# A change to a kernel

A Trainium2 kernel in raw Bass. Each change is traced through the code before it is run; then its result is given, and at the end why.

## The inputs

From the reference program:

~~~python
D_MODEL = 1024
BATCH = 1
SEQ = 256
DEPTH = 1
DEC_BATCH = 8
DEC_SEQ = 4
PAST_LEN = 2048
PAGE_SIZE = 128
POOL_WINDOWS = (2, 4, 8, 16)
POOL_GROUPS = len(POOL_WINDOWS)
POOL_GROUP_DIM = 128
POOL_DIM = POOL_GROUPS * POOL_GROUP_DIM
POOL_BUF = max(POOL_WINDOWS) - 1
N_HEADS = 8
HEAD_DK = 128
HEAD_DV = 128
QK_DIM = N_HEADS * HEAD_DK
V_DIM = N_HEADS * HEAD_DV
CONV_WIDTH = 4
CONV_DIM = 2 * QK_DIM + V_DIM
DELTA_CHUNK = 64
N_GROUPS = 4
EXPERTS_PER_GROUP = 8
N_EXPERTS = N_GROUPS * EXPERTS_PER_GROUP
TOP_K = 2
D_EXPERT = 256
IN_DIM = POOL_DIM + CONV_DIM + 2 * N_HEADS + V_DIM + 2 * D_MODEL
SPLITS = [int(s) for s in np.cumsum([POOL_DIM, CONV_DIM, N_HEADS, N_HEADS, V_DIM, D_MODEL])]
EPS = 1e-6
kernel_name = 'hybrid_pool_gdn_hmoe_step'
_drawn_inputs = setup_inputs
def setup_inputs(seed: int = 0) -> dict:
    key = jax.random.key(seed)
    ks = jax.random.split(key, 28)
    f32 = jnp.float32
    L = DEPTH
    def nrm(k, shape, scale):
        return jax.random.normal(k, shape, f32) * scale
    dt = jax.random.uniform(ks[11], (L, N_HEADS), f32, 0.001, 0.1)
    return {
        'x_prompt': nrm(ks[0], (BATCH, SEQ, D_MODEL), 1.0),
        'x_sample': nrm(ks[1], (DEC_BATCH, DEC_SEQ, D_MODEL), 1.0),
        'cache_pool': nrm(ks[2], (L, DEC_BATCH, POOL_BUF, POOL_DIM), 1.0),
        'cache_conv': nrm(ks[3], (L, DEC_BATCH, CONV_WIDTH - 1, CONV_DIM), 1.0),
        'state_delta': nrm(ks[4], (L, DEC_BATCH, N_HEADS, HEAD_DK, HEAD_DV), 0.3),
        'norm1_w': 1.0 + nrm(ks[5], (L, D_MODEL), 0.02),
        'w_in': nrm(ks[6], (L, D_MODEL, IN_DIM), D_MODEL ** -0.5),
        'w_pool': nrm(ks[7], (L, POOL_GROUPS, POOL_GROUP_DIM, POOL_GROUP_DIM), POOL_GROUP_DIM ** -0.5),
        'pool_scale': 1.0 + nrm(ks[8], (L, POOL_DIM), 0.1),
        'w_conv': nrm(ks[9], (L, CONV_WIDTH, CONV_DIM), CONV_WIDTH ** -0.5),
        'a_log': jnp.log(jax.random.uniform(ks[10], (L, N_HEADS), f32, 1.0, 16.0)),
        'dt_bias': jnp.log(jnp.expm1(dt)),
        'o_norm_w': 1.0 + nrm(ks[12], (L, HEAD_DV), 0.02),
        'w_branch_pool': nrm(ks[13], (L, POOL_DIM, D_MODEL), POOL_DIM ** -0.5),
        'w_branch_delta': nrm(ks[14], (L, V_DIM, D_MODEL), V_DIM ** -0.5),
        'w_out': nrm(ks[15], (L, D_MODEL, D_MODEL), D_MODEL ** -0.5),
        'norm2_w': 1.0 + nrm(ks[16], (L, D_MODEL), 0.02),
        'w_router_group': nrm(ks[17], (L, D_MODEL, N_GROUPS), D_MODEL ** -0.5),
        'b_router_group': nrm(ks[18], (L, N_GROUPS), 0.01),
        'w_router_expert': nrm(ks[19], (L, D_MODEL, N_GROUPS, EXPERTS_PER_GROUP), D_MODEL ** -0.5),
        'b_router_expert': nrm(ks[20], (L, N_GROUPS, EXPERTS_PER_GROUP), 0.01),
        'w_gate': nrm(ks[21], (L, N_EXPERTS, D_MODEL, D_EXPERT), D_MODEL ** -0.5),
        'w_up': nrm(ks[22], (L, N_EXPERTS, D_MODEL, D_EXPERT), D_MODEL ** -0.5),
        'w_down': nrm(ks[23], (L, N_EXPERTS, D_EXPERT, D_MODEL), D_EXPERT ** -0.5),
        'final_norm_w': 1.0 + nrm(ks[24], (D_MODEL,), 0.02),
    }
def setup_inputs(seed=0):
    import zlib
    import numpy as np
    out = dict(_drawn_inputs(seed))
    spreads = {}
    factors = {'b_router_expert': 5.374, 'final_norm_w': 2.856}
    for name, (base, spread) in spreads.items():
        noise = np.random.default_rng([zlib.crc32(name.encode()), seed]).standard_normal(out[name].shape)
        drawn = base * np.exp(spread * noise) if base else spread * noise
        out[name] = __import__('jax').numpy.asarray(drawn.astype(out[name].dtype))
    for name, factor in factors.items():
        out[name] = (out[name] * factor).astype(out[name].dtype)
    return out
~~~

## The kernel

This version passes the check below. Parts that the changes do not touch are left out, as marked.

~~~python
from contextlib import ExitStack
import concourse.bass as bass
from concourse import mybir
F32 = mybir.dt.float32
I32 = mybir.dt.int32
U32 = mybir.dt.uint32
ALU = mybir.AluOpType
ACT = mybir.ActivationFunctionType
AX = mybir.AxisListType
P = 128
D = 1024
KD = D // P
TP = 256
BD, TD = 8, 4
TS = BD * TD
T = TP + TS
TILES = [P, P, TS]
NT = len(TILES)
H = 8
DK = 128
NG = 4
PBUF = 15
CW = 4
NQKV = 3 * H
POOL_C, QKV_C = 0, NG * P
AB_C = QKV_C + NQKV * P
Z_C = AB_C + 2 * H
GATE_C = Z_C + H * P
NE, NGR, EPG = 32, 4, 8
FE = 256
QE = 4
CAP = P // QE
ROUNDS = -(-T // CAP)
QUADS = NE // QE
MORE_MAX = (ROUNDS - 1) * QUADS // 2
FAR = 1.0e6
LOW = -3.0e38
RW = 8 + NE
EPS = 1e-6
SLOT = 8 * 256
RA = 6
PROJ = ([QKV_C + P * c for c in range(NQKV)] + [POOL_C + P * g for g in range(NG)]
        + [Z_C + P * h for h in range(H)] + [GATE_C + P * m for m in range(2 * KD)])
N_V, N_POOL, N_Z, N_GATE, N_PROJ = 2 * H, NQKV, NQKV + NG, NQKV + NG + H, len(PROJ)
IN_ITEMS = N_PROJ // 2
BP_ITEMS, BD_ITEMS, WO_ITEMS = 2, 4, 4
A_ITEMS = IN_ITEMS + BP_ITEMS + BD_ITEMS + WO_ITEMS
ARENA = 50560
CE = CW - 1 + TP
EW = CE + BD * (CW - 1 + TD)
PE0 = PBUF + TP
EPW = PE0 + BD * (PBUF + TD)
NACC = EW - (CW - 1)
RAWC = CE - (CW - 1)
RAWN = EW - RAWC
LEAD_GATES = 9
Z_AHEAD = 2
GATE_AT = {2 * j: N_GATE + LEAD_GATES + j for j in range(2 * KD - LEAD_GATES)}
STATE_AT = {2 * h + 2: h for h in range(H)}
BP_AT = {2 * d + 2: d for d in range(KD)}
N_MASKED, HALF = 2 * H, P // 2
RTD_PREP_AT = 20
KDD_AT, RTD_AT, VND_AT, OD_AT, ODT_AT = 1, 3, 5, 7, 9
OSQ = [n + 1 + (H if n >= ODT_AT - 1 else 0) for n in range(2 * H)]
DIAG_AT = (N_GATE + 2) // 2 + RA - 1
EVEN_GATES, ODD_GATES = (8, 9, 11, 12), (2, 3, 4, 5)
UPS, DOWNS = (13, 14, 15, 6), (7, 10, 0, 1)
N_SLOTS = 16
WO_STEPS = [(2, None)] + [(t, j) for t in range(2) for j in range(WO_ITEMS)]
LAST_STEP = len(WO_STEPS) - 1
ORDER = (2, 0, 1)
LOGIT_BANK, RANK_BANK = {2: 6, 0: 7, 1: 6}, {2: 6, 0: 7, 1: 7}
ROW_BANK = (5, 6, 7, 2)
PIECES = [(0, 0), (1, 0), (0, 1), (1, 1), (2, None)]
NY = len(PIECES)
PEEL = 2
FIRST_TURNS, TURN = 1 + NT + 2, 1 + 2 + 1 + NT
def hybrid_step(nc, x_prompt, x_sample, cache_pool, cache_conv, state_delta, norm1_w, w_in, w_pool,
# ... lines 79 to 84 left out
    def dram(name, shape, dt=F32):
        return nc.dram_tensor(name, shape, dt, kind="Internal").ap()
    def image(name):
        flat = dram(name, (8 * (16 * 2 * H * P + 16),))
        blocks = flat.rearrange("(m r) -> m r", m=8)[:, 0:16 * 2 * H * P]
        return (flat[0:P * 2 * H * P].rearrange("(p n) -> p n", p=P),
                blocks.rearrange("m (j g i) -> m j g i", j=16, g=2 * H)[:, :, :, 0:16])
    a_image, a_blocks = image("a_image")
    x_image, x_blocks = image("x_image")
    with ExitStack() as ctx:
        def sb(name, shape, dt=F32):
            return ctx.enter_context(nc.sbuf_tensor(name, shape, dt))
        def sem(name):
            return ctx.enter_context(nc.semaphore(name))
        ps = [ctx.enter_context(nc.psum_tensor(f"ps{i}", [P, 512], F32)) for i in range(8)]
        arena = sb("arena", [P, ARENA])
        class Cut:
            def __init__(self, at):
                self.at = at
            def take(self, n, parts=P):
                self.at += n
                assert self.at <= ARENA, self.at
                return arena[0:parts, self.at - n:self.at]
        slots = [arena[:, SLOT * i:SLOT * (i + 1)] for i in range(2 * RA)]
        low = Cut(RA * SLOT)
        AT = low.take(2 * H * P).rearrange("p (g i) -> p g i", i=P)
        X = low.take(2 * H * P).rearrange("p (g i) -> p g i", i=P)
        XT = low.take(2 * H * P).rearrange("p (g i) -> p g i", i=P)
# ... lines 113 to 138 left out
        E = [high.take(EW) for _ in range(3)]
        EP = [high.take(EPW) for _ in range(2)]
        C = [high.take(NACC) for _ in range(2)]
        high.take(2 * T)
        sq_room = arena[:, RA * SLOT + 2 * 2 * H * P:RA * SLOT + 4 * 2 * H * P]
        SQ = [sq_room[:, T * j:T * (j + 1)] for j in range(8)]
# ... lines 145 to 157 left out
        RB = high.take(3 * TP).rearrange("p (r t) -> p r t", r=3)
# ... lines 159 to 184 left out
        Y = [RB[:, 0, :], RB[:, 1, :]]
        rbf = RB.rearrange("p r t -> p (r t)")
        R = [rbf[:, 0:P], rbf[:, P:2 * P]]
# ... lines 188 to 192 left out
        def scal(*dims):
            n = 1
            for d in dims:
                n *= d
            v = sc[:, scat[0]:scat[0] + n]
            scat[0] += n
            assert scat[0] <= 640
            if len(dims) == 2:
                v = v.rearrange("p (a b) -> p a b", a=dims[0])
            return v
# ... lines 203 to 231 left out
        G = b.take(NT * P).rearrange("p (n s) -> p n s", n=NT)
# ... lines 233 to 240 left out
        spots = h2T.rearrange("p k t -> p (k t)")[:, 0:4 * T].rearrange("p (r t) -> p r t", r=4)
# ... lines 242 to 266 left out
        def rcut(*dims):
            n = 1
            for d in dims:
                n *= d
            v = r[:, :, rcat[0]:rcat[0] + n]
            rcat[0] += n
            assert rcat[0] <= r.shape[2]
            return v.rearrange("p t (a b) -> p t a b", a=dims[0]) if len(dims) == 2 else v
# ... lines 275 to 283 left out
            def __missing__(self, n):
                self[n] = sem(n)
                return self[n]
        S = Sems()
        ring_in = [sem(f"ring_in{i}") for i in range(N_SLOTS)]
        def item_read(i):
            if i < IN_ITEMS:
                return S["proj"], 2 * i + 2
            i -= IN_ITEMS
            if i < BP_ITEMS:
                return S["bp_pe"], 4 * (i + 1)
            i -= BP_ITEMS
            if i < BD_ITEMS:
                return S["bd_pe"], 2 * (i + 1)
            return S["wo_pe"], len(WO_STEPS)
# ... lines 299 to 301 left out
        X_IN = {0: S["x_in"], 1: S["x_in1"], 2: S["x_in2"]}
        block = ctx.enter_context(nc.Block())
        @block.sync
        def _(sp):
# ... lines 306 to 342 left out
            def part_load(w, table, e, s):
                src = table[0, e] if isinstance(e, int) else table[0, bass.ds(e, 1)].rearrange("e a b -> (e a) b")
                a = src.shape[0] // P
                sp.dma_start(slots[s].rearrange("p (a n) -> p a n", a=a),
                             src.rearrange("(p a) n -> p a n", a=a)).then_inc(ring_in[s], 16)
            def gates(q, first, u):
                sp.wait_ge(S["m_gate"], q - 1)
                for e, s in enumerate(ODD_GATES if u else EVEN_GATES):
                    part_load(q, w_gate, first + e, s)
            def ups_downs(q, first):
                sp.wait_ge(S["m_up"], q)
                for e, s in enumerate(UPS):
                    part_load(q, w_up, first + e, s)
                sp.wait_ge(S["m_dn1"], q)
                for e, s in enumerate(DOWNS):
                    part_load(q, w_down, first + e, s)
# ... lines 359 to 377 left out
            def pair_loads(i, ahead):
                first, then = (i % (QUADS // 2)) * (2 * QE), (ahead % (QUADS // 2)) * (2 * QE)
                gates(2 * i + 2, then, 0)
                ups_downs(2 * i + 1, first + QE)
                gates(2 * i + 3, then + QE, 1)
                ups_downs(2 * i + 2, then)
            pair_loads(0, 1)
            sp.wait_ge(S["route"], 1)
            end = sp.value_load(more_i[0:1, 0:1], min_val=0, max_val=MORE_MAX) + QUADS // 2
            with sp.Fori(1, end - 1) as i:
# ... lines 388 to 399 left out
            def link(ins):
                chain[0] += 1
                ins.then_inc(S["pool_chain"], 1)
                pool.wait_ge(S["pool_chain"], chain[0])
            def fill(view, parts, pattern, base, mult, op, keep=1.0, other=0.0):
                link(nc.gpsimd.memset(view, keep))
                link(nc.gpsimd.affine_select(out=view, in_=view, compare_op=op, fill=other, base=base,
                                             pattern=pattern, channel_multiplier=mult))
# ... lines 408 to 477 left out
            def spread(v, m, n):
                return v.unsqueeze(2).to_broadcast([m, v.shape[1], n])
# ... lines 480 to 488 left out
            def mask_level(n):
                L, h = divmod(n, H)
                if n >= 2:
                    pool.wait_ge(S["y_pe"], n - 1)
                nc.gpsimd.tensor_tensor(am[n % 2].rearrange("p (c t) -> p c t", c=2), AT[:, 2 * h:2 * h + 2, :],
                                        lvl[L].unsqueeze(1).to_broadcast([P, 2, P]), ALU.mult).then_inc(S["atm"], 1)
# ... lines 495 to 542 left out
        def _(act):
            chain = [0]
            def link(ins):
                chain[0] += 1
                ins.then_inc(S["act_chain"], 1)
                act.wait_ge(S["act_chain"], chain[0])
# ... lines 549 to 556 left out
            def load_state(h, again):
                act.dma_start(Sd[:, h % 2], state_delta[0, :, h].rearrange("b k v -> k b v")).then_inc(
                    S[f"s{'2' if again else ''}_in{h % 2}"], 16)
            act.wait_ge(S["xn"], 1)
            nc.scalar.activation(t4[:, 0, 0:1], t4[:, 0, 0:1], ACT.Sqrt)
            def x_square(t):
                m = TILES[t]
                act.wait_ge(X_IN[t], 16)
                nc.scalar.activation(stage[0:m, D * t:D * t + D], xt[0:m, t, :], ACT.Square,
                                     accum_out=ss1[0:m, t:t + 1]).then_inc(S["sq_sum"], 1)
            def x_root(t):
                act.wait_ge(S["mean_sq"], ORDER.index(t) + 1)
                nc.scalar.activation(rs1[0:TILES[t], t:t + 1], rs1[0:TILES[t], t:t + 1], ACT.Sqrt).then_inc(S["root"], 1)
# ... lines 570 to 611 left out
            def silu(n):
                act.wait_ge(S["conv"], n + 1)
                nc.scalar.activation(qkvT[:, n, 0:TP], C[n % 2][:, 0:TP], ACT.Silu).then_inc(S["silu"], 1)
                nc.scalar.activation(qkvT[:, n, TP:T - TD].rearrange("p (b t) -> p b t", t=TD),
                                     C[n % 2][:, CE:CE + 7 * (BD - 1)].rearrange("p (b t) -> p b t", t=7)[:, :, 0:TD],
                                     ACT.Silu).then_inc(S["silu"], 1)
                nc.scalar.activation(qkvT[:, n, T - TD:T], C[n % 2][:, NACC - TD:NACC], ACT.Silu).then_inc(S["silu"], 1)
                if n < N_V:
                    if n >= 8:
                        act.wait_ge(S["ssd"], n // 4 - 1)
                    act.wait_ge(S["silu"], 3 * n + 3)
                    nc.scalar.activation(SQ[n % 8], qkvT[:, n, :], ACT.Square).then_inc(S["sqd"], 1)
            def raw_rows(j):
                act.wait_ge(S["raw_t"], 4 * j + 4)
                nc.scalar.activation(stage[0:RAWN, 512 * j:512 * j + 512], ps[2 + j % 2][0:RAWN, :],
                                     ACT.Copy).then_inc(S["raw_ev"], 1)
# ... lines 628 to 656 left out
            def rows_exp(h):
                act.wait_ge(S["dt"], 2 * h + 2)
                nc.scalar.activation(egq, ps[3][:, P:TP], ACT.Exp).then_inc(S["expd"], 1)
                nc.scalar.activation(Dt, Dt, ACT.Exp).then_inc(S["expd"], 1)
            def pool_rows(g):
                act.wait_ge(S["wp_pe"], g + 1)
                nc.scalar.activation(ypT[:, g, :], ps[7][:, 0:T], ACT.Copy,
                                     scale=smallT[:, 104 + g:105 + g]).then_inc(S["wp_ev"], 1)
# ... lines 665 to 711 left out
            def scan_vn(n):
                act.wait_ge(S["vn_pe"], n + 1)
                if n >= 2:
                    act.wait_ge(S["s_pe"], n - 1)
                nc.scalar.activation(vn[n % 2], ps[4][:, 0:P], ACT.Copy).then_inc(S["vn_ev"], 1)
            squares = [0]
            def o_square(src, t, h):
                n, m = squares[0], TILES[t]
                squares[0] += 1
                if n >= 2:
                    act.wait_ge(S["osq"], n - 1)
                nc.scalar.activation(osq[n % 2][0:m], src, ACT.Square,
                                     accum_out=oss[0:m, t, h:h + 1]).then_inc(S["osq"], 1)
            def scan_o(n):
                c, h = divmod(n, H)
                act.wait_ge(S["o_pe"], n + 1)
                src = ps[6][:, 0:P]
                nc.scalar.activation(oTok[:, c, h * P:(h + 1) * P], src, ACT.Copy)
                o_square(src, c, h)
# ... lines 731 to 760 left out
            def norm_rows(full_to, packed_to, w, done):
                act.dma_start(full_to, w.partition_broadcast(P)).then_inc(S[done], 16)
                for j in range(4):
                    act.dma_start(packed_to[TS * j:TS * j + TS, :],
                                  w[256 * j:256 * j + 256].partition_broadcast(TS)).then_inc(S[done], 16)
            norm_rows(n2b, n2bs, norm2_w[0], "nb_in")
            def step_square(n):
                t, j = WO_STEPS[n]
                act.wait_ge(S["wo_dve"], n + 1)
                src = x2s if t == 2 else x2[:, t, 256 * j:256 * j + 256]
                nc.scalar.activation(xgT_room[:, 256 * (n % 8):256 * (n % 8) + 256], src, ACT.Square,
                                     accum_out=oss[:, t, 0 if t == 2 else j:(0 if t == 2 else j) + 1]).then_inc(S["wo_sq"], 1)
            def flip_evac(n):
                t, j = WO_STEPS[n]
                act.wait_ge(S["h2_t"], n + 1)
                if t == 2:
                    nc.scalar.activation(h2T[:, :, TP:T].rearrange("p (g c) t -> p c g t", c=2),
                                         ps[2][:, 0:256].rearrange("p (c g t) -> p c g t", c=2, g=4), ACT.Copy).then_inc(S["h2_ev"], 1)
                else:
                    nc.scalar.activation(h2T[:, 2 * j:2 * j + 2, P * t:P * t + P],
                                         ps[2 + n % 2][:, 0:256].rearrange("p (c t) -> p c t", c=2), ACT.Copy).then_inc(S["h2_ev"], 1)
            def root(t):
                act.wait_ge(S["z_dve"], 2 * ORDER.index(t) + 1)
                nc.scalar.activation(rs1[:, t:t + 1], rs1[:, t:t + 1], ACT.Sqrt).then_inc(S["z_root"], 1)
            def scale_rows(t):
                act.wait_ge(S["z_dve"], 2 * ORDER.index(t) + 2)
                act.wait_ge(S["xp_pool"], {2: 1, 0: 5, 1: 9}[t])
                v = x2d if t == 2 else x2p[:, t]
                v = v.rearrange("p k q -> p (k q)")
                nc.scalar.activation(v, v, ACT.Copy, scale=rs1[:, t:t + 1]).then_inc(S["xp"], 1)
            for n in range(len(WO_STEPS)):
                if n >= 1:
                    flip_evac(n - 1)
                if n == 8:
                    act.wait_ge(S["wo_sq"], 1)
                step_square(n)
                if n == 1:
                    root(2)
                if n == 3:
                    scale_rows(2)
                if n == 5:
                    root(0)
                if n == 6:
                    scale_rows(0)
            root(1)
            scale_rows(1)
            act.wait_ge(S["rt_d"], 1)
            nc.scalar.activation(eg4, eg4, ACT.Exp).then_inc(S["rt_e"], 1)
            act.wait_ge(S["rt_d"], 2)
            nc.scalar.activation(ed, ed, ACT.Exp).then_inc(S["rt_e"], 1)
            def wait_from(s, v):
                if not isinstance(v, int) or v >= 1:
                    act.wait_ge(s, v)
            def rows_in(q, u):
                act.wait_ge(S["m_g1"], q + 1)
                wait_from(S["m_up"], q - 1)
                nc.scalar.activation(xgT[u][:, 4:8, :].rearrange("p k t -> p (k t)"), ps[1][:, :],
                                     ACT.Copy).then_inc(S["m_xg1"], 1)
            def quad_acts(i, u):
                q = 2 * i + u
                act.wait_ge(S["m_gate"], q + 1)
                wait_from(S["m_act"], q - 1)
                nc.scalar.activation(sg[u], ps[2][:, 0:FE], ACT.Silu).then_inc(S["m_sg"], 1)
                rows_in(q + 1, 1 - u)
                act.wait_ge(S["m_aT"], q + 1)
                nc.scalar.activation(actT[u].rearrange("p c t -> p (c t)"), ps[4][:, 0:FE], ACT.Copy).then_inc(S["m_aTev"], 1)
                act.wait_ge(S["m_dn0"], q + 1)
                wait_from(S["m_y"], q * NY)
                nc.scalar.activation(dn[:, 0:512], ps[5][:, :], ACT.Copy).then_inc(S["m_dnA"], 1)
            rows_in(0, 0)
            for i in range(PEEL):
                for u in range(2):
                    quad_acts(i, u)
                if i == 0:
                    act.wait_ge(S["xp_pool"], len(WO_STEPS))
                    norm_rows(fnb, fnbs, final_norm_w, "nb_in")
            act.wait_ge(S["route"], 1)
            end = act.value_load(more_i[0:1, 0:1], min_val=0, max_val=MORE_MAX) + QUADS // 2
            with act.Fori(PEEL, end) as i:
                for u in range(2):
                    quad_acts(i, u)
            nc.scalar.activation(t4[:, 0, 0:1], t4[:, 0, 0:1], ACT.Sqrt)
            for j, (t, half) in enumerate(PIECES):
                act.wait_ge(S["m_yadd"], end * (2 * NY) + (j + 1 - NY))
                src = x2s if t == 2 else x2[:, t, 512 * half:512 * half + 512]
                n = src.shape[1]
                to = lead[:, t:t + 1] if half == 0 else tail_sq[:, t:t + 1]
                nc.scalar.activation(dn[:, 0:n] if t == 2 else xgT_room[:, n * j:n * j + n], src, ACT.Square,
                                     accum_out=to).then_inc(S["wo_sq"], 1)
                if j >= 2:
                    act.wait_ge(S["z_dve"], 2 * NT + j - 1)
                    nc.scalar.activation(rs1[:, t:t + 1], rs1[:, t:t + 1], ACT.Sqrt).then_inc(S["z_root"], 1)
            act.wait_ge(S["sd_out"], 16 * H)
            act.wait_ge(S["out_dma"], 32)
        @block.tensor
        def _(pe):
            mm = nc.tensor.matmul
            def flip(out, in_, m):
                return nc.tensor.transpose(out, in_, ident[0:m, 0:m])
            pe.wait_ge(S["masks"], 1)
            def x_flips(t, ks):
                m = TILES[t]
                pe.wait_ge(X_IN[t], 16)
                for k in ks:
                    flip(ps[k][:, P * t:P * t + m], xt[0:m, t, k * P:(k + 1) * P], m)
            def scale_rows_out(t):
                m = TILES[t]
                pe.wait_ge(S["xn"], ORDER.index(t) + 2)
                mm(ps[t][:, T:T + m], ones[0:m, :], rs_diag[0:m, t, 0:m], start=True, stop=True).then_inc(S["x_t"], 1)
            x_flips(2, range(KD))
            x_flips(0, range(KD))
            pe.wait_ge(S["small_in"], 16 * 5)
            flip(ps[7][:, T:T + 117], smallrows, 117).then_inc(S["small_t"], 1)
            x_flips(1, range(KD - 1))
            pe.wait_ge(S["small_ev"], 1)
            x_flips(1, [KD - 1])
            for t in ORDER:
                scale_rows_out(t)
            def proj(n):
                item = n // 2
                if n % 2 == 0:
                    pe.wait_ge(ring_in[item % RA], 16 * (item // RA + 1))
                if n >= 2:
                    pe.wait_ge(S["proj_free"], free[n - 2])
                w = slots[item % RA].rearrange("p (k n) -> p k n", k=KD)
                for k in range(KD):
                    if n == 0:
                        pe.wait_ge(S["ht_done"], k + 1)
                    last = mm(ps[n % 2][:, 0:T], w[:, k, P * (n % 2):P * (n % 2) + P], hT[:, k, :],
                              start=(k == 0), stop=(k == KD - 1))
                last.then_inc(S["proj"], 1)
            def squares(j):
                pe.wait_ge(S["sqd"], 4 * j + 4)
                for g in range(4):
                    last = mm(ps[7][32 * g:32 * g + 32, 0:T], one_of_32[:, j, :], SQ[(4 * j + g) % 8],
                              start=(j == 0), stop=(j == 3))
                last.then_inc(S["ssd"], 1)
            def squares_back():
                pe.wait_ge(S["ss_sc"], 1)
                for t, m in enumerate(TILES):
                    last = flip(ps[7][0:m, P * t:P * t + P], ss_rows[:, P * t:P * t + m], P)
                last.then_inc(S["ssd"], 1)
            def raw_flip(n):
                pe.wait_ge(S["proj_free"], free[n])
                pe.wait_ge(S["e_cache"], n + 1)
                j = n // 4
                if n % 4 == 0 and j >= 2:
                    pe.wait_ge(S["raw_ev"], j - 1)
                flip(ps[2 + j % 2][0:RAWN, P * (n % 4):P * (n % 4) + P], E[n % 3][:, RAWC:EW], P).then_inc(S["raw_t"], 1)
# ... lines 910 to 947 left out
            def new_pool(g):
                pe.wait_ge(S["proj_free"], free[N_POOL + g])
                if g == 0:
                    pe.wait_ge(S["raw_ev"], NQKV // 4)
                    pe.wait_ge(S["g_scal"], 1)
                flip(ps[2][0:PBUF, g * P:(g + 1) * P], EP[g % 2][:, TP:TP + PBUF], P)
                flip(ps[6][0:TS, g * P:(g + 1) * P], C[g % 2][:, 0:TS], P).then_inc(S["newp_t"], 1)
            def pool_mix(g):
                pe.wait_ge(S["pool_dve"], g + 1)
                if g == 0:
                    pe.wait_ge(S["ss_sc"], 2)
                else:
                    pe.wait_ge(S["wp_ev"], g)
                mm(ps[7][:, 0:T], wpool[:, g, :], pooled[:, g, :], start=True, stop=True).then_inc(S["wp_pe"], 1)
# ... lines 962 to 970 left out
            def prep(h):
                pe.wait_ge(S["rb"], 3 * h + 3)
                if h >= 1:
                    pe.wait_ge(S["prep_done"], h)
                mm(ps[3][:, 0:TP], ones, RB[:, 0, :], start=True, stop=True)
                mm(ps[3][:, TP:2 * TP], ones, RB[:, 1, :], start=True, stop=True)
                mm(ps[4][:, 0:TP], ones, RB[:, 2, :], start=True, stop=True).then_inc(S["rows"], 1)
                for c in range(2):
                    last = mm(ps[5][:, TP * c:TP * c + TP].rearrange("p (r t) -> p r t", r=2),
                              qkvT[:, H + h, P * c:P * c + P], qkvT[:, h:h + H + 1:H, P * c:P * c + P],
                              start=True, stop=True)
                last.then_inc(S["qk_pe"], 1)
# ... lines 983 to 1022 left out
            def state_products(h):
                pe.wait_ge(S[f"s_in{h % 2}"], 16 * (h // 2 + 1))
                for b_ in range(BD):
                    at = TP + TD * b_
                    last = mm(sdv[:, h, :, TD * b_:TD * b_ + TD], Sd[:, h % 2, b_, :], qkvT[:, h:h + H + 1:H, at:at + TD],
                              start=True, stop=True)
                last.then_inc(S["sd_pe"], 1)
# ... lines 1030 to 1071 left out
            def scan_a(n):
                c, h = divmod(n, H)
                if n >= 2:
                    pe.wait_ge(S["kd_done"], n - 1)
                bank = ps[2 + n % 2]
                flip(bank[:, 0:P], qkvT[:, 2 * H + h, P * c:P * c + P], P)
                last = flip(bank[:, P:2 * P], qkvT[:, H + h, P * c:P * c + P], P)
                if c == 1:
                    pe.wait_ge(S["s_ev"], h + 1)
                    last = mm(bank[:, 2 * P:3 * P], qkvT[:, H + h, P:TP], St[:, h, :], start=True, stop=True)
                last.then_inc(S["vt_pe"], 1)
            def scan_b(n):
                c, h = divmod(n, H)
                pe.wait_ge(S["R_done"], n + 1)
                if n == 0:
                    pe.wait_ge(S["merge"], 3 * H)
                if n >= 1:
                    pe.wait_ge(S["vn_ev"], n)
                mm(ps[4][:, 0:P], XT[:, 2 * h + c, :], R[n % 2], start=True, stop=True).then_inc(S["vn_pe"], 1)
# ... lines 1091 to 1103 left out
            def by_rows(src, done):
                for h in range(H):
                    last = flip(ps[5 + 2 * (h // 4)][0:TS, P * (h % 4):P * (h % 4) + P], src(h), P)
                last.then_inc(S[done], 1)
            def ring_wait(item):
                pe.wait_ge(ring_in[item % RA], 16 * (item // RA + 1))
            def branch_pool(d):
                item = IN_ITEMS + d // 4
                if d % 4 == 0:
                    ring_wait(item)
                if d >= 1:
                    pe.wait_ge(S["bp_dve"], d)
                w = slots[item % RA].rearrange("p (k n) -> p k n", k=NG)
                for k in range(NG):
                    last = mm(ps[1][:, 0:T], w[:, k, P * (d % 4):P * (d % 4) + P], ypT[:, k, :],
                              start=(k == 0), stop=(k == NG - 1))
                last.then_inc(S["bp_pe"], 1)
# ... lines 1121 to 1151 left out
            def decode_state(h):
                pe.wait_ge(S["vx_done"], h + 1)
                if h >= 1:
                    pe.wait_ge(S["sdn_dve"], 2 * h)
                for j in range(2):
                    last = mm(ps[j][:, :], kdd[:, h, :], vx[h % 2][:, 4 * j:4 * j + 4, :].rearrange("p b e -> p (b e)"),
                              start=True, stop=True)
                last.then_inc(S["sdn_pe"], 1)
# ... lines 1160 to 1203 left out
            def step_flip(n):
                t, j = WO_STEPS[n]
                pe.wait_ge(S["wo_dve"], n + 1)
                if n >= 2:
                    pe.wait_ge(S["h2_ev"], n - 1)
                for c in range(2):
                    src = x2s[:, P * c:P * c + P] if t == 2 else x2[:, t, 256 * j + P * c:256 * j + P * c + P]
                    last = flip(ps[2 + n % 2][:, P * c:P * c + P], src, P)
                last.then_inc(S["h2_t"], 1)
# ... lines 1213 to 1239 left out
            def gathers(t, first=False, last_tile=False):
                src = x2d if t == 2 else x2p[:, t]
                for k in range(KD):
                    ins = mm(ps[k // 4][:, P * (k % 4):P * (k % 4) + P], src[:, k, :], G[:, t, :],
                             start=(first and k % 4 == 0), stop=(last_tile and k % 4 == 3), skip_group_check=True)
                    if last_tile and k % 4 == 3:
                        ins.then_inc(S[f"m_g{k // 4}"], 1)
            def sample_squares(n):
                if n == 1:
                    pe.wait_ge(S["wo_sq"], 1)
                else:
                    pe.wait_ge(S["wo_sq"], len(WO_STEPS) + NY)
                mm(ps[7][:, 0:1], same_tok[:, :], oss[:, 2, 0:1] if n == 1 else tail_sq[:, 2:3],
                   start=True, stop=True).then_inc(S["ssq_pe"], 1)
# ... lines 1254 to 1271 left out
                    step_logits(n - 1)
                if n == 3:
                    step_rank(2, True, True)
                if n == 6:
                    step_rank(0, True, True)
            step_flip(LAST_STEP)
            pe.wait_ge(S["seating"], 4)
            step_rank(1, True, False)
            step_logits(LAST_STEP)
            pe.wait_ge(S["xp"], 1)
            pe.wait_ge(S["m_G"], 1)
            gathers(2, first=True)
            step_rank(1, False, True)
            pe.wait_ge(S["xp"], 2)
            pe.wait_ge(S["m_G"], 2)
            gathers(0)
            pe.wait_ge(S["xp"], 3)
            pe.wait_ge(S["m_G"], 3)
            gathers(1, last_tile=True)
            for s in ORDER:
                m = TILES[s]
                last = mm(ps[6][:, 0:NE], ones[0:m, :], picks[0:m, s, :], start=(s == ORDER[0]), stop=(s == ORDER[-1]))
            last.then_inc(S["ranked"], 1)
            def wait_from(s, v):
                if not isinstance(v, int) or v >= 1:
                    pe.wait_ge(s, v)
            def loaded(table, i, u):
                n = i + 1 if table in (EVEN_GATES, ODD_GATES) else 2 * i + u + 1
                for s in table:
                    base = A_ITEMS // RA if s < RA else 0
                    pe.wait_ge(ring_in[s], (n + base) * 16)
            def products(i, u, table, to):
                w = [slots[s].rearrange("p (k n) -> p k n", k=KD) for s in table]
                for k in range(KD):
                    if table in (EVEN_GATES, ODD_GATES) and k == 4:
                        pe.wait_ge(S["m_xg1"], 2 * i + u + 1)
                    for e in range(QE):
                        last = mm(to[CAP * e:CAP * e + CAP, 0:FE], xgT[u][:, k, CAP * e:CAP * e + CAP], w[e][:, k, :],
                                  start=(k == 0), stop=(k == KD - 1))
                return last
            def gather_next(q):
                pe.wait_ge(S["m_G"], q + (NT + 1))
                for k in range(KD):
                    for t in ORDER:
                        src = x2d if t == 2 else x2p[:, t]
                        last = mm(ps[k // 4][:, P * (k % 4):P * (k % 4) + P], src[:, k, :], G[:, t, :],
                                  start=(t == ORDER[0]), stop=(t == ORDER[-1]))
                    if k % 4 == 3:
                        last.then_inc(S[f"m_g{k // 4}"], 1)
            def spot_rows():
                for k in range(4):
                    pe.wait_ge(S["spots"], k + 1)
                    for t, m in enumerate(TILES):
                        last = mm(ps[ROW_BANK[k]][:, P * t:P * t + m], ones[0:m, :], spots[0:m, k, P * t:P * t + m],
                                  start=True, stop=True)
                    last.then_inc(S["rows_pe"], 1)
            def quad_products(i, u):
                q = 2 * i + u
                pe.wait_ge(S["m_xg0"], q + 1)
                wait_from(S["m_sg"], q)
                loaded(ODD_GATES if u else EVEN_GATES, i, u)
                products(i, u, ODD_GATES if u else EVEN_GATES, ps[2]).then_inc(S["m_gate"], 1)
                gather_next(q)
                wait_from(S["m_act"], q)
                loaded(UPS, i, u)
                products(i, u, UPS, ps[3]).then_inc(S["m_up"], 1)
                if isinstance(q, int) and q == 0:
                    pe.wait_ge(S["m_sg"], 1)
                    spot_rows()
                pe.wait_ge(S["m_act"], q + 1)
                wait_from(S["m_yadd"], q * NY)
                for c in range(2):
                    last = flip(ps[4][:, P * c:P * c + P], act_[u][:, P * c:P * c + P], P)
                last.then_inc(S["m_aT"], 1)
                pe.wait_ge(S["m_aTev"], q + 1)
                if isinstance(q, int) and q == 0:
                    pe.wait_ge(S["rows_ev"], 4)
                wait_from(S["m_dnA"], q)
                wait_from(S["m_dnV"], q)
                loaded(DOWNS, i, u)
                for half in range(2):
                    for c in range(2):
                        for e in range(QE):
                            w = slots[DOWNS[e]].rearrange("p (c n) -> p c n", c=2)
                            last = mm(ps[5 + half][CAP * e:CAP * e + CAP, :], actT[u][:, c, CAP * e:CAP * e + CAP],
                                      w[:, c, 512 * half:512 * half + 512], start=(c == 0), stop=(c == 1))
                    last.then_inc(S[f"m_dn{half}"], 1)
                pe.wait_ge(S["m_back"], q + 1)
                pe.wait_ge(S["m_dnA"], q + 1)
                for j, (t, half) in enumerate(PIECES):
                    bank = ps[4 if (NY * u + j) % 2 else 7]
                    wait_from(S["m_yadd"], q * NY + (j - 1))
                    if j == 2:
                        pe.wait_ge(S["m_dnV"], q + 1)
                    if t == 2:
                        for g in range(4):
                            last = mm(bank[TS * g:TS * g + TS, 0:256], back[:, TP:T], dn[:, 256 * g:256 * g + 256],
                                      start=True, stop=True)
                    else:
                        last = mm(bank[:, :], back[:, P * t:P * t + P], dn[:, 512 * half:512 * half + 512],
                                  start=True, stop=True)
                    last.then_inc(S["m_y"], 1)
            for i in range(PEEL):
                for u in range(2):
                    quad_products(i, u)
            pe.wait_ge(S["route"], 1)
            end = pe.value_load(more_i[0:1, 0:1], min_val=0, max_val=MORE_MAX) + QUADS // 2
            with pe.Fori(PEEL, end) as i:
                for u in range(2):
                    quad_products(i, u)
            pe.wait_ge(S["m_yadd"], end * (2 * NY))
            sample_squares(2)
        @block.vector
        def _(dve):
            V = nc.vector
            chain = [0]
            def link(ins):
                chain[0] += 1
                ins.then_inc(S["dve_chain"], 1)
                dve.wait_ge(S["dve_chain"], chain[0])
            def last_as(ins, s, v):
                ins.then_inc(S[s], 1)
                dve.wait_ge(S[s], v)
            def spread(v, m, n):
                return v.unsqueeze(2).to_broadcast([m, v.shape[1], n])
            last_as(V.memset(sc[:, :], 1.0), "xn", 1)
            def x_mean(t):
                m = TILES[t]
                dve.wait_ge(S["sq_sum"], ORDER.index(t) + 1)
                V.tensor_scalar(rs1[0:m, t:t + 1], ss1[0:m, t:t + 1], 1.0 / D, EPS, ALU.mult, ALU.add).then_inc(S["mean_sq"], 1)
            def x_scale(t):
                m = TILES[t]
                dve.wait_ge(S["root"], ORDER.index(t) + 1)
                link(V.reciprocal(rs1[0:m, t:t + 1], rs1[0:m, t:t + 1]))
                V.tensor_scalar(rs_diag[0:m, t, 0:m], ident[0:m, 0:m], rs1[0:m, t:t + 1], None, ALU.mult).then_inc(S["xn"], 1)
            def x_scale_rows(t):
                dve.wait_ge(S["x_t"], ORDER.index(t) + 1)
                return V.tensor_copy(rs_rows[:, P * t:P * t + TILES[t]], ps[t][:, T:T + TILES[t]])
            dve.wait_ge(S["masks"], 1)
            x_mean(2)
# ... lines 1412 to 1517 left out
                def new(a):
                    return a[:, PE0:EPW].rearrange("p (b r) -> p b r", b=BD)[:, :, PBUF:]
# ... lines 1520 to 1579 left out
            def d_bank(i):
                return ps[i][0:TS, 0:H * TS].rearrange("p (h t) -> p h t", h=H)
# ... lines 1582 to 1604 left out
            def sample_rows():
                dve.wait_ge(S["sd_pe"], H)
                link(V.tensor_tensor(tmpd, sdv[:, :, 1, :], rows_d[:, 1], ALU.mult))
                link(V.tensor_tensor(RTd, qkvT[:, 2 * H:3 * H, TP:T], rows_d[:, 3], ALU.mult))
                link(V.tensor_copy(oTd, sdv[:, :, 0, :]))
                V.tensor_tensor(RTd, RTd, tmpd, ALU.subtract).then_inc(S["rtd"], 1)
# ... lines 1611 to 1628 left out
            def scan_s(n):
                c, h = divmod(n, H)
                dve.wait_ge(S["s_pe"], n + 1)
                if c == 0:
                    ins = V.tensor_copy(St[:, h, :], ps[0][:, 0:P])
                else:
                    ins = V.scalar_tensor_tensor(St[:, h, :], St[:, h, :], eGl[:, 1, h:h + 1], ps[0][:, 0:P],
                                                 ALU.mult, ALU.add)
                ins.then_inc(S["s_ev"], 1)
            def branch_pool(d):
                dve.wait_ge(S["bp_pe"], d + 1)
                V.scalar_tensor_tensor(gT[:, d, :], gT[:, d, :], 1.0, ps[1][:, 0:T], ALU.add, ALU.mult).then_inc(S["bp_dve"], 1)
            def spread_v(h):
                if h >= 2:
                    dve.wait_ge(S["sdn_pe"], h - 1)
                V.tensor_tensor(vx[h % 2], vnd[:, h, :].unsqueeze(1).to_broadcast([TS, BD, P]),
                                spread(bmask[0:TS], TS, P), ALU.mult).then_inc(S["vx_done"], 1)
            def new_state(h):
                dve.wait_ge(S["sd_mul"], h + 1)
                dve.wait_ge(S["sdn_pe"], h + 1)
                for j in range(2):
                    v = Sd[:, h % 2, 4 * j:4 * j + 4, :].rearrange("p b e -> p (b e)")
                    V.tensor_tensor(v, v, ps[j][:, :], ALU.add).then_inc(S["sdn_dve"], 1)
# ... lines 1652 to 1701 left out
            def step_evac(n):
                t, j = WO_STEPS[n]
                dve.wait_ge(S["wo_pe"], n + 1)
                v = x2s if t == 2 else x2[:, t, 256 * j:256 * j + 256]
                V.scalar_tensor_tensor(v, ps[4 + n % 2][:, 0:256], 0.5, v, ALU.mult, ALU.add).then_inc(S["wo_dve"], 1)
            def row_scale(t):
                if t == 2:
                    dve.wait_ge(S["ssq_pe"], 1)
                    V.tensor_scalar(rs1[:, 2:3], ps[7][:, 0:1], 1.0 / D, EPS, ALU.mult, ALU.add).then_inc(S["z_dve"], 1)
                else:
                    dve.wait_ge(S["wo_sq"], 4 * t + 5)
                    V.tensor_scalar(rs1[:, t:t + 1], oss[:, t, WO_ITEMS - 1:WO_ITEMS], lead[:, t:t + 1], 1.0 / D, ALU.add,
                                    ALU.mult).then_inc(S["z_dve"], 1)
                dve.wait_ge(S["z_root"], ORDER.index(t) + 1)
                V.reciprocal(rs1[:, t:t + 1], rs1[:, t:t + 1]).then_inc(S["z_dve"], 1)
                dve.wait_ge(S["z_dve"], 2 * ORDER.index(t) + 2)
            def lead_sum(t):
                dve.wait_ge(S["wo_sq"], 4 * t + 4)
                link(V.tensor_reduce(lead[:, t:t + 1], oss[:, t, 0:WO_ITEMS - 1], AX.X, ALU.add))
                link(V.tensor_scalar(lead[:, t:t + 1], lead[:, t:t + 1], D * EPS, None, ALU.add))
# ... lines 1722 to 1735 left out
            def seat(t):
                dve.wait_ge(S["ranked"], ORDER.index(t) + 1)
                link(V.tensor_tensor(prode[:, t], oh[:, t], ps[RANK_BANK[t]][:, 0:NE].unsqueeze(1).to_broadcast([P, 2, NE]),
                                     ALU.mult))
                last_as(V.tensor_reduce(rank[:, t, :], prode[:, t], AX.X, ALU.add), "seating", 2 * ORDER.index(t) + 2)
                link(V.scalar_tensor_tensor(spot[:, t, :], mi[:, t, 8:10], float(CAP), rank[:, t, :], ALU.mult, ALU.add))
                link(V.tensor_scalar(late[:, t, :], rank[:, t, :], float(CAP), FAR, ALU.is_ge, ALU.mult))
                link(V.tensor_tensor(near[:, t, :], spot[:, t, :], late[:, t, :], ALU.add))
                return seat_rows(t, near)
            def seat_rows(t, seats):
                link(V.tensor_scalar(G[:, t, :], column_no[:, :], seats[:, t, 0:1], None, ALU.is_equal))
                return V.scalar_tensor_tensor(G[:, t, :], column_no[:, :], seats[:, t, 1:2], G[:, t, :], ALU.is_equal, ALU.add)
# ... lines 1748 to 1750 left out
                    row_scale(2)
                if n == 2:
                    pick(2)
                if n == 4:
                    seat(2).then_inc(S["m_G"], 1)
                    lead_sum(0)
                if n == 5:
                    row_scale(0)
                    pick(0)
                if n == 6:
                    seat(0).then_inc(S["m_G"], 1)
                if n == 7:
                    lead_sum(1)
            dve.wait_ge(S["h2_t"], len(WO_STEPS))
            V.tensor_copy(h2T[:, KD - 2:KD, P:2 * P], ps[2 + LAST_STEP % 2][:, 0:256].rearrange("p (c t) -> p c t", c=2)).then_inc(S["h2_last"], 1)
            row_scale(1)
            pick(1)
            seat(1).then_inc(S["m_G"], 1)
            V.tensor_tensor(eg4, lg[:, :, 0:NGR], mxg[:, :, 0:1].to_broadcast([P, NT, NGR]), ALU.subtract).then_inc(S["rt_d"], 1)
            V.tensor_tensor(ed, mxe[:, :, 1:2], mxe[:, :, 0:1], ALU.subtract).then_inc(S["rt_d"], 1)
            def wait_from(s, v):
                if not isinstance(v, int) or v >= 1:
                    dve.wait_ge(s, v)
            def rows_in(q, u):
                dve.wait_ge(S["m_g0"], q + 1)
                wait_from(S["m_up"], q - 1)
                V.tensor_copy(xgT[u][:, 0:4, :].rearrange("p k t -> p (k t)"), ps[0][:, :]).then_inc(S["m_xg0"], 1)
            rows_in(0, 0)
            link(V.tensor_tensor(full, rank.unsqueeze(3).to_broadcast([P, NT, 2, ROUNDS - 1]),
                                 over[:, 1:].unsqueeze(1).unsqueeze(1).to_broadcast([P, NT, 2, ROUNDS - 1]), ALU.is_ge))
            link(V.tensor_reduce(rnd, full, AX.X, ALU.add))
            link(V.scalar_tensor_tensor(cf, rnd, float(NE * CAP - CAP), spot, ALU.mult, ALU.add))
            dve.wait_ge(S["rt_e"], 2)
            link(V.tensor_reduce(pg, eg4, AX.X, ALU.add))
            link(V.tensor_scalar(w12[:, :, 1:2], ed, 1.0, None, ALU.add))
            link(V.tensor_tensor(w12[:, :, 0:1], w12[:, :, 1:2], pg, ALU.mult))
            link(V.reciprocal(w12[:, :, 0:1], w12[:, :, 0:1]))
            V.tensor_tensor(w12[:, :, 1:2], w12[:, :, 0:1], ed, ALU.mult).then_inc(S["rt_d"], 1)
            dve.wait_ge(S["ranked"], NT + 1)
            link(V.tensor_reduce(cnt, ps[6][:, 0:NE], AX.X, ALU.max))
            link(V.tensor_tensor(itc, cnt.to_broadcast([P, ROUNDS]), over[:, :], ALU.is_gt))
            link(V.tensor_reduce(itf, itc, AX.X, ALU.add))
            V.tensor_scalar(more_i[:, :], itf, float(QUADS // 2), -float(QUADS // 2), ALU.mult, ALU.add).then_inc(S["route"], 1)
            def seats_of_next(src, turns):
                V.tensor_scalar(cc, src, float(P), None, ALU.subtract).then_inc(S["turns"], 1)
                dve.wait_ge(S["turns"], turns + 1)
                for t in ORDER:
                    V.tensor_scalar(G[:, t, :], column_no[:, :], cc[:, t, 0:1], None, ALU.is_equal).then_inc(S["turns"], 1)
                dve.wait_ge(S["turns"], turns + (1 + NT))
                for t in ORDER:
                    ins = V.scalar_tensor_tensor(G[:, t, :], column_no[:, :], cc[:, t, 1:2], G[:, t, :], ALU.is_equal, ALU.add)
                ins.then_inc(S["m_G"], 1)
            def way_back(turns):
                V.scalar_tensor_tensor(back, rows_c[:, 0, :], place[:, 0:1], rows_w[:, 0, :], ALU.is_equal, ALU.mult).then_inc(S["turns"], 1)
                V.scalar_tensor_tensor(back1, rows_c[:, 1, :], place[:, 0:1], rows_w[:, 1, :], ALU.is_equal, ALU.mult).then_inc(S["turns"], 1)
                dve.wait_ge(S["turns"], turns + 2)
                V.tensor_tensor(back, back, back1, ALU.add).then_inc(S["m_back"], 1)
            def next_place(turns):
                V.tensor_scalar(place[:, :], place[:, :], float(P), None, ALU.add).then_inc(S["turns"], 1)
                dve.wait_ge(S["turns"], turns + 1)
            def quad_acts(i, u):
                q = 2 * i + u
                rows_in(q + 1, 1 - u)
                dve.wait_ge(S["m_sg"], q + 1)
                dve.wait_ge(S["m_up"], q + 1)
                wait_from(S["m_aT"], q - 1)
                V.tensor_tensor(act_[u].rearrange("p (c q) -> p c q", c=2), sg[u].rearrange("p (q c) -> p c q", c=2),
                                ps[3][:, 0:FE].rearrange("p (q c) -> p c q", c=2), ALU.mult).then_inc(S["m_act"], 1)
                if isinstance(q, int) and q == 0:
                    for k in range(4):
                        dve.wait_ge(S["rows_pe"], k + 1)
                        V.tensor_copy((rows_c if k < 2 else rows_w)[:, k % 2, :], ps[ROW_BANK[k]][:, 0:T]).then_inc(S["rows_ev"], 1)
                    dve.wait_ge(S["rows_ev"], 4)
                    way_back(1 + NT)
                dve.wait_ge(S["m_dn1"], q + 1)
                wait_from(S["m_y"], q * NY)
                V.tensor_copy(dn[:, 512:1024], ps[6][:, :]).then_inc(S["m_dnV"], 1)
                for j, (t, half) in enumerate(PIECES):
                    bank = ps[4 if (NY * u + j) % 2 else 7]
                    dve.wait_ge(S["m_y"], q * NY + (j + 1))
                    v = x2s if t == 2 else x2[:, t, 512 * half:512 * half + 512]
                    V.tensor_tensor(v, v, bank[:, 0:v.shape[1]], ALU.add).then_inc(S["m_yadd"], 1)
                next_place(q * TURN + FIRST_TURNS)
                way_back(q * TURN + (FIRST_TURNS + 1))
                seats_of_next(cc, q * TURN + (FIRST_TURNS + 3))
            dve.wait_ge(S["m_g1"], 1)
            seats_of_next(cf, 0)
            for i in range(PEEL):
                for u in range(2):
                    quad_acts(i, u)
            end = dve.value_load(more_i[0:1, 0:1], min_val=0, max_val=MORE_MAX) + QUADS // 2
            with dve.Fori(PEEL, end) as i:
                for u in range(2):
                    quad_acts(i, u)
            def fin_scale(t):
                if t == 2:
                    dve.wait_ge(S["ssq_pe"], 2)
                    V.tensor_scalar(rs1[:, 2:3], ps[7][:, 0:1], 1.0 / D, EPS, ALU.mult, ALU.add).then_inc(S["z_dve"], 1)
                else:
                    dve.wait_ge(S["wo_sq"], len(WO_STEPS) + 3 + t)
                    V.tensor_scalar(rs1[:, t:t + 1], tail_sq[:, t:t + 1], 1.0 / D, lead[:, t:t + 1], ALU.mult,
                                    ALU.add).then_inc(S["z_dve"], 1)
            def fin_rows(t):
                dve.wait_ge(S["z_root"], NT + t + 1)
                link(V.reciprocal(rs1[:, t:t + 1], rs1[:, t:t + 1]))
                v, w = (x2s, fnbs) if t == 2 else (x2[:, t, :], fnb)
                V.scalar_tensor_tensor(v, v, rs1[:, t:t + 1], w, ALU.mult, ALU.mult).then_inc(S["fin_y"], 1)
            dve.wait_ge(S["wo_sq"], len(WO_STEPS) + 2)
            link(V.tensor_scalar(lead, lead, 1.0 / D, EPS, ALU.mult, ALU.add))
            dve.wait_ge(S["nb_in"], 16 * 10)
            fin_scale(0)
            fin_scale(1)
            fin_rows(0)
            fin_scale(2)
            fin_rows(1)
            fin_rows(2)
_INS = ['x_prompt', 'x_sample', 'cache_pool', 'cache_conv', 'state_delta', 'norm1_w', 'w_in', 'w_pool', 'pool_scale',
        'w_conv', 'a_log', 'dt_bias', 'o_norm_w', 'w_branch_pool', 'w_branch_delta', 'w_out', 'norm2_w',
        'w_router_group', 'b_router_group', 'w_router_expert', 'b_router_expert', 'w_gate', 'w_up', 'w_down',
        'final_norm_w']
_OUTS = [(1, TP, D), (BD, TD, D), (1, 1, PBUF, NG * P), (1, 1, CW - 1, NQKV * P), (1, 1, H, DK, DK),
         (1, BD, PBUF, NG * P), (1, BD, CW - 1, NQKV * P), (1, BD, H, DK, DK)]
def kernel(**inputs):
    import numpy as _np
    import concourse.bacc as _bacc
    from concourse import mybir as _mybir
    from concourse.bass_utils import run_bass_kernel_spmd as _run
    nc = _bacc.Bacc("TRN2", target_bir_lowering=False, num_devices=1)
    arrays, args = {}, []
    for name in _INS:
        a = _np.ascontiguousarray(inputs[name])
        arrays[f"in_{name}_dram"] = a
        args.append(nc.dram_tensor(f"in_{name}_dram", a.shape, _mybir.dt.from_np(a.dtype), kind="ExternalInput").ap())
    for i, shape in enumerate(_OUTS):
        args.append(nc.dram_tensor(f"out_{i}_dram", shape, _mybir.dt.float32, kind="ExternalOutput").ap())
    hybrid_step(nc, *args)
    r = _run(nc, [arrays], core_ids=[0])
    return tuple(r.results[0][f"out_{i}_dram"] for i in range(len(_OUTS)))
~~~

## The check

Each version is built for the chip and then run in the instruction-level simulator with its race detector on. The run must end, and the outputs must be finite and agree with the reference within bounds. A version can fail by a data race, a semaphore race, a deadlock, NaN or inf, wrong values, a read of memory that it has not written, or a refusal by the build. The simulator fills memory that was never written with NaN and refuses most reads of bytes that still belong to an earlier tile.

## Change 1, to the kernel above

~~~diff
--- before.py
+++ after.py
@@ -821,9 +821,9 @@
                 act.wait_ge(S["m_gate"], q + 1)
                 wait_from(S["m_act"], q - 1)
                 nc.scalar.activation(sg[u], ps[2][:, 0:FE], ACT.Silu).then_inc(S["m_sg"], 1)
-                rows_in(q + 1, 1 - u)
                 act.wait_ge(S["m_aT"], q + 1)
                 nc.scalar.activation(actT[u].rearrange("p c t -> p (c t)"), ps[4][:, 0:FE], ACT.Copy).then_inc(S["m_aTev"], 1)
+                rows_in(q + 1, 1 - u)
                 act.wait_ge(S["m_dn0"], q + 1)
                 wait_from(S["m_y"], q * NY)
                 nc.scalar.activation(dn[:, 0:512], ps[5][:, :], ACT.Copy).then_inc(S["m_dnA"], 1)
@@ -1331,18 +1331,19 @@
                 wait_from(S["m_sg"], q)
                 loaded(ODD_GATES if u else EVEN_GATES, i, u)
                 products(i, u, ODD_GATES if u else EVEN_GATES, ps[2]).then_inc(S["m_gate"], 1)
-                gather_next(q)
                 wait_from(S["m_act"], q)
                 loaded(UPS, i, u)
                 products(i, u, UPS, ps[3]).then_inc(S["m_up"], 1)
                 if isinstance(q, int) and q == 0:
                     pe.wait_ge(S["m_sg"], 1)
+                    pe.wait_ge(S["route"], 1)
                     spot_rows()
                 pe.wait_ge(S["m_act"], q + 1)
                 wait_from(S["m_yadd"], q * NY)
                 for c in range(2):
                     last = flip(ps[4][:, P * c:P * c + P], act_[u][:, P * c:P * c + P], P)
                 last.then_inc(S["m_aT"], 1)
+                gather_next(q)
                 pe.wait_ge(S["m_aTev"], q + 1)
                 if isinstance(q, int) and q == 0:
                     pe.wait_ge(S["rows_ev"], 4)
@@ -1810,7 +1811,6 @@
                 dve.wait_ge(S["turns"], turns + 1)
             def quad_acts(i, u):
                 q = 2 * i + u
-                rows_in(q + 1, 1 - u)
                 dve.wait_ge(S["m_sg"], q + 1)
                 dve.wait_ge(S["m_up"], q + 1)
                 wait_from(S["m_aT"], q - 1)
@@ -1822,6 +1822,7 @@
                         V.tensor_copy((rows_c if k < 2 else rows_w)[:, k % 2, :], ps[ROW_BANK[k]][:, 0:T]).then_inc(S["rows_ev"], 1)
                     dve.wait_ge(S["rows_ev"], 4)
                     way_back(1 + NT)
+                rows_in(q + 1, 1 - u)
                 dve.wait_ge(S["m_dn1"], q + 1)
                 wait_from(S["m_y"], q * NY)
                 V.tensor_copy(dn[:, 512:1024], ps[6][:, :]).then_inc(S["m_dnV"], 1)
~~~

### Trace

1. The hunks in order.
 - ACT `quad_acts`: `rows_in(q + 1, 1 - u)` (reads ps[1], writes xgT[1-u][:,4:8], waits m_g1, m_up, increments m_xg1) moves after the m_aTev copy.
 - PE `quad_products`: `gather_next(q)` (writes ps[0], ps[1], reads G, x2d, x2p, waits m_G, increments m_g0, m_g1) moves after the act_ flips; for q == 0 `pe.wait_ge(S["route"], 1)` is added before `spot_rows()`.
 - DVE `quad_acts`: `rows_in(q + 1, 1 - u)` (reads ps[0], writes xgT[1-u][:,0:4], m_xg0) moves after the act_ product and, at q = 0, after `way_back(1 + NT)`.

2. Why route is waited on: does `spot_rows` write a bank still being read? ROW_BANK = (5, 6, 7, 2). Bank 6 holds the picks counts read by `V.tensor_reduce(cnt, ps[6][:, 0:NE], ...)`. Formerly `gather_next(0)` waited m_G >= 4, which DVE raises in `seats_of_next(cf, 0)` after route. With the gather later, the new wait covers it: route is incremented by more_i, issued after `link` on the reduce. Bank 7 was read by rank `seat` ops before m_G 3. Bank 5 carried step results, read before wo_dve; the earlier step waits order those. Bank 2 is the gate bank, read by Silu; m_sg >= 1 is waited. These close.

3. Does the route wait deadlock at q = 0? DVE before route: `rows_in(0,0)` needs m_g0 >= 1, from `gathers(1, last_tile=True)`; rt_e >= 2 from ACT, issued before `rows_in(0, 0)`; ranked >= NT+1, issued by PE before quads. rt_e needs rt_d 1 and 2, issued before. None needs PE's quad 0. Closed. Other route waiters use >= 1 and the value stays 1.

4. q = 0 trip. PE: m_xg0 >= 1 from rows_in(0,0); gates, k == 4 waits m_xg1 >= 1; m_gate = 1. ups, m_up = 1. m_sg 1 from ACT on m_gate 1. spot_rows needs spots k+1; their producer and consumers on the Pool side are left out in part. DVE: `dve.wait_ge(S["m_g1"], 1)`, seats_of_next(cf,0) raises m_G to 4; quad_acts(0,0) waits m_sg 1, m_up 1, m_act = 1, copies four row banks, way_back. PE waits m_act 1, flips, m_aT = 1, then gather_next(0) on m_G >= 4: present. m_g0 = 2, m_g1 = 2. PE then waits m_aTev 1: ACT waits m_aT 1, copies: available. rows_ev 4: done by DVE. ACT rows_in(1,1) waits m_g1 >= 2: issued. DVE rows_in waits m_g0 >= 2, then m_dn1. PE downs go on without m_xg waits. No cycle.

5. Does gather_next(q) overwrite ps[0]/ps[1] before rows_in(q) read them? At PE quad q, m_xg0 >= q+1 and, at k == 4, m_xg1 >= q+1 precede the gate matmuls, which precede the gather. Closed by those waits.

6. Does rows_in(q+1) overwrite xgT[1-u] while quad q-1 reads it? `wait_from(S["m_up"], q)` with argument q+1, so q+1-1 = q: m_up q means quad q-1's ups finished. Unchanged. PE quad q+1 reads xgT[1-u] only after m_xg0, m_xg1 >= q+2. Closed.

7. G overwrite: `seats_of_next(cc, …)` at the end of DVE quad q rewrites G, which gather_next(q) reads. Formerly DVE's rows_in wait m_g0 >= q+2 stood first; it still precedes in the same quad. But m_g0 covers only k < 4; k 4..7 read G until m_g1. What orders them? DVE waits m_dn1 >= q+1 and m_y, incremented by later PE matmuls; matmuls complete in program order per the Trainium skill, after the gather. Even with the new position the gather precedes downs. Closed. At q = 0 the first seats wait m_g1 >= 1.

8. Waits implied by the removed order. ACT's Silu into sg[u] waits m_act q-1; independent. PE's UPS write ps[3] waits m_act q, which formerly and now covers quad q-1. m_sg q gate write to ps[2]: at q = 1, bank 2 still holds spot row k = 3; rows_ev 4 was waited in quad 0. Closed. actT[u] is written by ACT at m_aT q+1, following quad q-2's downs in PE order. dn writes untouched.

9. Bank sharing: flips write ps[4], while DVE and ACT read ps[0], ps[1] after their own increments. m_g0 fires with PE still writing ps[1]; DVE reads ps[0]: distinct banks. ACT's ps[4] copy overlaps the gather in ps[0]/ps[1]: distinct. way_back's SBUF operands are untouched.

10. Middle trip q = 4, u = 0 in Fori: PE gather waits m_G >= 8: 3 initial, +1 from cf, +1 per quad 0..3 = 8. Issued by DVE end of quad 3, which needs m_y of quad 3 only. Race detector on ACT's rows_in: m_g1 >= 6, one increment per gather. The last quad's gather still feeds rows_in of both engines, so counts balance; afterwards ACT's final squares into xgT_room wait m_yadd, and DVE's last rows_in precedes its yadd.

11. xgT_room at the end: ACT's own rows_in precedes its `m_dnA` copy, whose increment PE waits for before the `m_y` matmuls, and PE's reads finish before m_y. The riskiest access is `spot_rows` into ps[6], closed by the added route wait. Bank 5, 7 history and `spots` sit partly in omitted `pick`, `step_rank` and Pool code; h2T, whose room spots aliases, is not touched by the diff. Pool's spots writing may wait semaphores not shown, but no increment was removed. The forecast is a pass.

Verdict before the run: it passes the check (chance of passing: 88 in 100).

### Result

The version passed the check. It also gave the right result on a Trainium2 chip.

## Why change 1 passed

A near version failed with a data race:

~~~text
PsumBankConflict: PSUM bank conflict (core 0): PE WRITE(ps6) and the earlier DVE READ(ps6) both use PSUM bank 6, partitions 0-31, and nothing orders them: the earlier instruction is DVE instruction #566 and engine PE is only synchronized with DVE instructions through #565.
Prior Instruction I-5653 : DVE TensorReduce wait:S[ranked]>=4 out=[dt.float32@sb_small_set+1:[[64, 128], [1, 1]]] in=[dt.float32@ps6_set:[[512, 128], [1, 32]]] op=AluOpType.max axis=AxisListType.X  update:S[dve_chain]++1
[cut]
~~~

From that version to this one:

~~~diff
--- before.py
+++ after.py
@@ -1337,4 +1337,5 @@
                 if isinstance(q, int) and q == 0:
                     pe.wait_ge(S["m_sg"], 1)
+                    pe.wait_ge(S["route"], 1)
                     spot_rows()
                 pe.wait_ge(S["m_act"], q + 1)
@@ -1347,5 +1348,4 @@
                 if isinstance(q, int) and q == 0:
                     pe.wait_ge(S["rows_ev"], 4)
-                    pe.wait_ge(S["route"], 1)
                 wait_from(S["m_dnA"], q)
                 wait_from(S["m_dnV"], q)
~~~

The most fragile place is the first trip, where `spot_rows()` writes PSUM banks that earlier readers may still hold. `ROW_BANK = (5, 6, 7, 2)` puts its second row set in `ps[6]`. That bank holds the pick counts until DVE runs `V.tensor_reduce(cnt, ps[6][:, 0:NE], AX.X, ALU.max)`.

In the passing kernel before the change, `gather_next(0)` stood ahead of `spot_rows()`. It waited for `m_G >= 4`, and the fourth increment comes from `seats_of_next(cf, 0)`, which DVE issues after the route result. The change moves that gather below the flips, so its protection leaves too. The added `pe.wait_ge(S["route"], 1)` replaces it: `link` makes DVE wait for the reduce before it goes on to the `more_i` write that raises `route`.

The near version had the same wait, but after the `rows_ev` wait, too late for the write. Its message names this pair: `PE WRITE(ps6)` against the DVE `TensorReduce` that waits `S[ranked]>=4`, with PE synchronized only through #565 while the read is #566.

The deciding rule is in the code and the message; the Trainium skill adds that two engines on one bank and quadrant collide. The wait cannot deadlock: nothing DVE needs before `route` comes from PE's quad 0.

The trace in hindsight. The forecast was right. Step 2 decided it: it found bank 6, the former `m_G >= 4` wait and the `route` wait that takes its place; step 3 showed the new wait has no cycle.

Step 10 says the seats at the end of quad 3 need "m_y of quad 3 only". That is false: DVE's quad 3 also waits on `m_g0`, `m_sg`, `m_up`, `m_aT` and `m_dn1` before them. Its sum 3 + 1 + 4 = 8 is right.

Steps 4 and 11 left open the Pool writer of `spots`, which is not printed; the simulator pass and the chip's right result show no fault there in these runs.

To carry over. When a block is moved later on one engine, check whether a wait inside it was also guarding an unrelated write that now runs first, such as a reused PSUM bank, and whether its replacement stands before that write.
